# A change to a kernel

A Trainium2 kernel in Tile. Each change is traced through the code before it is run; then its result is given, and at the end why.

## The inputs

From the reference program:

~~~python
D_MODEL = 1024
BATCH = 1
SEQ = 512
DEPTH = 1
PLE_DIM = 256
RMS_EPS = 1e-6
ROPE_THETA = 10000.0
RET_HEADS = 8
RET_DK = D_MODEL // RET_HEADS
RET_DV = 2 * RET_DK
RET_CHUNK = 128
RET_QK_W = RET_HEADS * RET_DK
RET_V_W = RET_HEADS * RET_DV
NSA_HEADS = 16
NSA_GROUPS = 2
NSA_HPG = NSA_HEADS // NSA_GROUPS
NSA_DH = 64
NSA_Q_W = NSA_HEADS * NSA_DH
NSA_KV_W = NSA_GROUPS * NSA_DH
NSA_GATE_W = 3 * NSA_HEADS
CMP_LEN = 32
CMP_STRIDE = 16
CMP_HIDDEN = 256
SEL_BLOCK = 64
SEL_TOPN = 8
WINDOW = 512
NSA_QBLOCK = 64
FORCE_SCORE = 1e6
NEG_INF = -1e30
MLP_HIDDEN = 4 * D_MODEL
IN_SPLITS = [RET_QK_W, RET_QK_W, RET_V_W, RET_V_W, NSA_Q_W] + [NSA_KV_W] * 6 + [NSA_GATE_W]
D_IN = sum(IN_SPLITS)
kernel_name = "hybrid_retention_nsa_gated_block"
_drawn_inputs = setup_inputs
def setup_inputs(seed: int = 0) -> dict:
    key = jax.random.key(seed)
    ks = jax.random.split(key, 24)
    nrm = lambda k, shape, fan_in: jax.random.normal(k, shape, jnp.float32) * (fan_in ** -0.5)
    gain = lambda k, shape: 1.0 + 0.02 * jax.random.normal(k, shape, jnp.float32)
    L = DEPTH
    offs = jax.random.randint(ks[2], (BATCH, 1), 0, 1024, dtype=jnp.int32)
    return {
        "x": jax.random.normal(ks[0], (BATCH, SEQ, D_MODEL), jnp.float32),
        "p": jax.random.normal(ks[1], (DEPTH, BATCH, SEQ, PLE_DIM), jnp.float32),
        "positions": offs + jnp.arange(SEQ, dtype=jnp.int32)[None, :],
        "norm_mix_g": gain(ks[3], (L, D_MODEL)),
        "w_in": nrm(ks[4], (L, D_MODEL, D_IN), D_MODEL),
        "ret_gn_g": gain(ks[5], (L, RET_V_W)),
        "w_ret_o": nrm(ks[6], (L, RET_V_W, D_MODEL), RET_V_W),
        "cmp_pe_k": 0.1 * jax.random.normal(ks[7], (L, CMP_LEN, NSA_DH), jnp.float32),
        "cmp_k_w1": nrm(ks[8], (L, CMP_LEN * NSA_DH, CMP_HIDDEN), CMP_LEN * NSA_DH),
        "cmp_k_w2": nrm(ks[9], (L, CMP_HIDDEN, NSA_DH), CMP_HIDDEN),
        "cmp_pe_v": 0.1 * jax.random.normal(ks[10], (L, CMP_LEN, NSA_DH), jnp.float32),
        "cmp_v_w1": nrm(ks[11], (L, CMP_LEN * NSA_DH, CMP_HIDDEN), CMP_LEN * NSA_DH),
        "cmp_v_w2": nrm(ks[12], (L, CMP_HIDDEN, NSA_DH), CMP_HIDDEN),
        "w_nsa_o": nrm(ks[13], (L, NSA_Q_W, D_MODEL), NSA_Q_W),
        "w_merge_gate": nrm(ks[14], (L, D_MODEL, 2 * D_MODEL), D_MODEL),
        "w_out": nrm(ks[15], (L, D_MODEL, D_MODEL), D_MODEL),
        "norm_mlp_g": gain(ks[16], (L, D_MODEL)),
        "w_mlp_up": nrm(ks[17], (L, D_MODEL, MLP_HIDDEN), D_MODEL),
        "w_mlp_down": nrm(ks[18], (L, MLP_HIDDEN, D_MODEL), MLP_HIDDEN),
        "norm_ple_g": gain(ks[19], (L, D_MODEL)),
        "w_ple_gate": nrm(ks[20], (L, D_MODEL, D_MODEL), D_MODEL),
        "w_ple_proj": nrm(ks[21], (L, PLE_DIM, D_MODEL), PLE_DIM),
        "norm_final_g": gain(ks[22], (D_MODEL,)),
    }
def setup_inputs(seed=0):
    import zlib
    import numpy as np
    out = dict(_drawn_inputs(seed))
    spreads = {}
    factors = {'norm_mix_g': 4.362,
     'ret_gn_g': 8.0,
     'cmp_pe_k': 22.559,
     'cmp_pe_v': 30.16,
     'norm_mlp_g': 12.611,
     'norm_ple_g': 200.0,
     'norm_final_g': 22.487,
     'w_ple_gate': 21.688,
     'p': 8.0,
     'w_ple_proj': 8.0}
    for name, (base, spread) in spreads.items():
        noise = np.random.default_rng([zlib.crc32(name.encode()), seed]).standard_normal(out[name].shape)
        drawn = base * np.exp(spread * noise) if base else spread * noise
        out[name] = __import__('jax').numpy.asarray(drawn.astype(out[name].dtype))
    for name, factor in factors.items():
        out[name] = (out[name] * factor).astype(out[name].dtype)
    return out
~~~

## The kernel

This version passes the check below. Parts that the changes do not touch are left out, as marked.

~~~python
from contextlib import ExitStack
import numpy as np
import concourse.bass as bass
import concourse.tile as tile
from concourse import mybir
F32 = mybir.dt.float32
F32R = mybir.dt.float32r
I32 = mybir.dt.int32
AF = mybir.ActivationFunctionType
ALU = mybir.AluOpType
AX = mybir.AxisListType
PSUM = bass.MemoryType.PSUM
P = 128
S = 512
# ... lines 15 to 17 left out
NQ = 4
# ... lines 19 to 31 left out
class Piece:
    def __init__(self, src, n=1024, width=512, keep=None, mark=0):
        self.src, self.n, self.width = src, n, width
        self.keep, self.mark = keep, mark
        self.raw, self.hi, self.lo = None, {}, {}
        self.other = ()
        self.first = None
    def load(self, sp):
        if isinstance(self.src, list):
            for i, x in enumerate(self.src):
                w = self.n // len(self.src)
                sp.dma_start(self.raw[:, i * w : (i + 1) * w], x)
        else:
            sp.dma_start(self.raw, self.src)
    def parts(self, c0=0, c1=None):
        return [(self, i) for i in range(c0 // self.width, -(-(c1 or self.n) // self.width))] if self.width else [(self, 0)]
    def cols(self, c0, c1):
        i = c0 // self.width
        c = slice(c0 - i * self.width, c1 - i * self.width)
        return self.hi[i][:, c], self.lo[i][:, c]
class Item:
    def __init__(self, cost, pe=None, post=None, parts=(), look=None, apart=False, eager=False):
        self.cost, self.pe, self.post, self.parts = cost, pe, post, tuple(parts)
        self.apart = apart
        self.eager = eager
        self.look = (4 - len(self.parts) if self.parts else 0) if look is None else look
def weave(a, b):
    ta, tb = sum(i.cost for i in a) or 1, sum(i.cost for i in b) or 1
# ... lines 60 to 72 left out
        self.take, self.give = tuple(take), tuple(give)
        self.end = None
def arrange(ops, rings):
# ... lines 76 to 78 left out
    slot, out = {}, []
    ops = list(ops)
    while ops:
        best = None
        for i, op in enumerate(ops):
# ... lines 84 to 100 left out
        t, _, i = best
# ... lines 102 to 113 left out
def _layer_kernel(ctx, tc, a, out):
# ... lines 115 to 118 left out
    P_ = {}
    def open_(name, **kw):
        g = tc.tile_pool(name=name, reuse_waits="tile", **kw)
        P_[name] = g.__enter__()
# ... lines 123 to 128 left out
    wp = open_("wp", bufs=2)
    sm = open_("sm", bufs=2)
    dram = open_("dram", bufs=1, space=bass.MemoryType.DRAM)
    psp = open_("psp", bufs=1, space=PSUM)
    def bank(tag, shape=(P, S)):
        return psp.tile(list(shape), F32, tag=tag, name="ps_" + tag, bufs={"s": 2, "t": 2}.get(tag, 1))
# ... lines 135 to 138 left out
    def issue(p):
        if p.keep:
            if p.raw is None:
                p.raw = P_[p.keep].tile([P, p.n], F32, name=f"raw_{p.keep}_{p.mark}")
# ... lines 143 to 146 left out
            p.raw = wp.tile([P, p.n], F32, tag="raw", name="raw", bufs=3)
# ... lines 148 to 150 left out
    def part_tile(p, i, c, tag):
        if p.keep:
            return P_[p.keep].tile([P, c.stop - c.start], F32R, name=f"{tag}_{p.keep}_{p.mark}_{i}")
        if p.first is not None and (p.first + i) % 6 > 3:
            return P_["ew"].tile([P, c.stop - c.start], F32R, tag=tag, name=tag, bufs=2)
        return wp.tile([P, c.stop - c.start], F32R, tag=tag, name=tag, bufs=4)
    def split_part(p, i, low=True, eng=dve):
# ... lines 158 to 166 left out
        if low and i not in p.lo:
            p.lo[i] = part_tile(p, i, c, "lo")
            eng.tensor_tensor(p.lo[i], p.raw[:, c], p.hi[i].bitcast(F32), op=ALU.subtract)
# ... lines 170 to 177 left out
    def run(items):
        for it in items:
            order.extend(it.parts)
        for p, _ in order:
# ... lines 182 to 184 left out
        for it in items:
            for _ in it.parts:
                if not it.apart:
                    split(n, eng=pool if order[n][1] in order[n][0].other else dve)
                n += 1
            if it.pe:
                it.pe()
            for p, _ in it.parts:
                if not p.width and not p.keep:
                    used(p)
            if it.post and it.eager:
                it.post()
            ahead, j = it.look, n
            while ahead and j < len(order) and (order[j][0].raw is not None or order[j][0].keep):
                ahead -= bool(order[j][0].width)
                split(j, ahead > 0, pool if order[j][1] in order[j][0].other else dve)
                j += 1
            if it.pe and it.cost > 0.25:
                for fn in [deferred.pop(0) for _ in range(len(deferred))]:
                    fn()
            if it.post and not it.eager:
                it.post()
    def mm3(ps, sh, sl, mh, ml, first, last, again=False):
        pe.matmul(ps, sh, mh, start=first, stop=False, skip_group_check=again)
        pe.matmul(ps, sh, ml, start=False, stop=False, skip_group_check=again)
        pe.matmul(ps, sl, mh, start=False, stop=last, skip_group_check=again)
    def dense(tag, pieces, xs, post, nsub=2, off=0):
# ... lines 212 to 214 left out
        its, seen = [], set()
        for part in np.array_split(np.arange(nk), nsub):
            mine = [mats[i] for i in part]
            new = []
            for p, c, _ in mine:
# ... lines 220 to 229 left out
            fin = (lambda: post(st["ps"])) if part[-1] == nk - 1 else None
# ... lines 231 to 253 left out
    def parts(pool_, t, tag, name, late=False, **kw):
# ... lines 255 to 257 left out
        low = lambda: dve.tensor_tensor(lo, t, hi.bitcast(F32), op=ALU.subtract)
# ... lines 259 to 263 left out
    T = {"blk": {}}
# ... lines 265 to 274 left out
    for name in ("w_mlp_up", "w_mlp_down"):
        wb[name] = a[name].rearrange("(q i) k (j c) -> i j q k c", i=2, j=2)
        sums[name] = {x: dram.tile([16, P, S], F32, name=f"{x}_{name}") for x in ("s1", "s2", "s3", "s4")}
    def sum_steps(chunks):
        copies, adds = [], {}
        for c, (name, q0) in enumerate(chunks):
            q = slice(q0, q0 + 2)
            w = lambda i, j: wb[name][i, j, q].rearrange("q k c -> k q c")
            t = {x: v[q].rearrange("q k c -> k q c") for x, v in sums[name].items()}
            copies.append([(t["s1"], w(1, 1)), (t["s3"], w(0, 0)), (t["s2"], w(0, 0)), (t["s4"], w(0, 1))])
            for l, level in enumerate(([("s1", w(1, 0)), ("s3", w(1, 0))], [("s2", t["s1"])], [("s4", t["s2"])])):
                adds.setdefault(c + l, []).extend((t[x], src) for x, src in level)
        return [[lambda x=x: act.dma_start(*x) for x in g] for g in copies], [[lambda x=x: pool.dma_start(*x, accum_op=ALU.add, max_dma_last_dim=4 * S) for x in adds[n]] for n in sorted(adds)]
    def token_rstd(accs, tag, where="t"):
        def sums():
            ps = bank(where)
            for t in range(NQ):
                for i, acc in enumerate(accs):
                    pe.matmul(ps[:, 2 * t : 2 * t + 2], T[acc][:, t * P : (t + 1) * P], ones[:, 0:2], start=i == 0, stop=i == len(accs) - 1)
            T["ss"] = ps
        def after():
            v = sm.tile([P, NQ], F32, tag=tag + "v", name="v")
            dve.tensor_scalar(v, T["ss"][:, 0 : 2 * NQ].rearrange("p (t o) -> p t o", o=2)[:, :, 0], 1.0 / D, EPS, op0=ALU.mult, op1=ALU.add)
            T[tag] = rsqrt(v, NQ, tag)
        return Item(0.3, sums, after)
# ... lines 300 to 305 left out
    items = []
    add = items.append
    def tables():
        H = S // 2
        def angles():
            ang, kk, kh = T["tb"] = [*(P_["n1"].tile([P, S], F32, name=f"tb{i}") for i in range(2)), P_["nx"].tile([P, S], F32, tag="nr1", name="tb2")]
            dve.tensor_copy(kk[:, 0:H], T["pos_i"])
            for i, ci in enumerate((C_INVN, C_INVR)):
                dve.tensor_scalar_mul(ang[:, i * H : (i + 1) * H], kk[:, 0:H], cst[:, ci : ci + 1])
            dve.tensor_scalar(kk, ang, float(1.0 / (2 * np.pi)), MAGIC, op0=ALU.mult, op1=ALU.add)
            dve.tensor_scalar_add(kk, kk, -MAGIC)
        def turns_():
# ... lines 318 to 320 left out
            dve.tensor_tensor(kk, kk, kh, op=ALU.subtract)
# ... lines 322 to 329 left out
        def ends(n, name, cs, o):
            ang, kk, _ = T["tb"]
            s_ = slice(n * H, n * H + H)
            r_ = slice(64 * o, 64 * o + 64)
            for i in range(2):
                x_ = slice(64 * i, 64 * i + 64)
                c_ = slice(H * i, H * i + H)
# ... lines 337 to 340 left out
        return [Item(0, None, f) for f in (angles, turns_, lambda: folded(0), lambda: folded(1), *(lambda x=x, o=o: ends(*x, o) for x in ((0, "n", C_SGNN), (1, "r", C_SGNR)) for o in range(2)))]
# ... lines 342 to 345 left out
    w_pp = [Piece(a["w_ple_proj"][i]) for i in range(2)]
    NV = 304
    w_nv = [Piece(a["w_nvg"][:, 3 * c : min(3 * c + 3, KT), :].rearrange("p k n -> p (k n)"), NV * min(3, KT - 3 * c), NV) for c in range(3)]
# ... lines 349 to 394 left out
    for nh in range(2):
        for t in range(NQ):
# ... lines 397 to 416 left out
            if (nh, t) == (0, 3):
                bc = over_partitions("n0", lambda: T["rb"])
                add(token_rstd(("acc", "acc_b"), "n0"))
            elif (nh, t) == (1, 1):
                add(bc)
    def make_h(k):
        if k < KT:
            t = T["ht", k] = P_["a0"].tile([P, S], F32, tag="ht", name="ht", bufs=3)
            dve.scalar_tensor_tensor(t, T["xT"][:, k, :], gains[:, G_MIX + k : G_MIX + k + 1], T["rb"], op0=ALU.mult, op1=ALU.mult)
            act.activation(T["h"][k][0], t, AF.Copy)
        if k:
            dve.tensor_tensor(T["h"][k - 1][1], T["ht", k - 1], T["h"][k - 1][0].bitcast(F32), op=ALU.subtract)
# ... lines 429 to 433 left out
    def rope_nsa(ps, scale=1.0, add=True):
        t1 = P_["nx"].tile([P, S], F32, tag="nr1", name="nr1")
        t2 = P_["nx"].tile([P, S], F32, tag="nr2", name="nr2")
        dve.stream_shuffle(t2, ps, HALF_SHUFFLE)
        dve.scalar_tensor_tensor(t1, ps, scale, T["cos_n"], op0=ALU.mult, op1=ALU.mult)
        dve.scalar_tensor_tensor(t2, t2, scale, T["sin_n"], op0=ALU.mult, op1=ALU.mult)
        if not add:
            return t1, t2
        pool.tensor_tensor(t1, t1, t2, op=ALU.add)
        return t1
    def post_nv():
        vcat = T["vcat"]
        for t in range(NQ):
# ... lines 447 to 450 left out
            dve.tensor_tensor(vcat[:, :, :, t, 64:128], vv, vcat[:, :, :, t, 0:64].bitcast(F32), op=ALU.subtract)
        dve.tensor_scalar(gate, gate, 0.5, 0.5, op0=ALU.mult, op1=ALU.add)
    for k in range(KT):
        add(Item(0, None, lambda k=k: make_h(k + 2) if k + 2 <= KT else None))
# ... lines 455 to 462 left out
    def cmp_start():
        n1 = open_("n1", bufs=1)
        T["dup"] = [n1.tile([P, 2, S], F32, name=f"dup{i}") for i in range(2)]
        T["pes"] = n1.tile([P, 2, 16], F32, name="pes")
        T["w2"] = n1.tile([P, 2, 2, 128], F32, name="w2")
        sp.dma_start(T["pes"], a["cmp_pe"])
        sp.dma_start(T["w2"], a["cmp_w2"])
        T["mask"] = n1.tile([P, 256], F32, tag="gl1", name="mask")
# ... lines 471 to 476 left out
    w_cmp = [[Piece(a["cmp_w1"][i, c], width=0, keep="oret") for c in range(4)] for i in range(2)]
    def load_cmp(i, c):
        p = w_cmp[i][c]
        p.raw = T["o_ret"][:, 2 * c : 2 * c + 2, :].rearrange("p a b -> p (a b)")
        sp.dma_start(p.raw, p.src)
    def blocks(i, groups=(0, 1)):
        if 0 in groups:
            T["blk"][i] = P_["n1"].tile([P, 16, 64], F32, tag="blk", name="blk")
# ... lines 485 to 506 left out
    def post_key(br):
# ... lines 508 to 510 left out
        def take(t1):
            for g in range(2):
# ... lines 513 to 516 left out
                d2 = T["kc2"][g][:, 32:].rearrange("p (b r j) -> p b r j", b=NQ, r=2)[:, :, br, :]
                act.activation(d1[r_], src, AF.Copy)
                act.activation(d1[o_], src, AF.Copy)
                pool.tensor_tensor(d2[r_], src, d1[r_].bitcast(F32), op=ALU.subtract)
                pool.tensor_tensor(d2[o_], src, d1[r_].bitcast(F32), op=ALU.subtract)
        return post
    vc = dense("t", [Piece(a["w_nsa"][1])], hs, post_vc)
    kc = dense("s", [Piece(a["w_nsa"][0])], hs, post_kc)
    ks = dense("d", [Piece(a["w_nsa"][2])], hs, post_key(0))
    kw = dense("v", [Piece(a["w_nsa"][3])], hs, post_key(1))
    def compress(i):
        w1 = w_cmp[i]
        st = {}
        its = []
        for c2 in range(2):
            def go(c2=c2):
                if c2 == 0:
                    st["pc"] = bank("st"[i])
                for c in (2 * c2, 2 * c2 + 1):
                    for j in range(4):
                        jj = 4 * c + j
                        r0 = 64 * (j % 2)
                        pe.matmul(st["pc"][r0 : r0 + 62, 0:256], T["blk"][i][:, jj, 0:62], w1[c].raw[:, j * 256 : (j + 1) * 256], start=jj < 2, stop=jj >= 14)
            def post(c2=c2):
# ... lines 541 to 545 left out
                n1 = P_["n1"]
                pc = st["pcs"] = n1.tile([64, 256], F32, tag="pcs", name="pcs")
                act.activation(pc[0:62], st["pc"][64:126, 0:256], AF.Copy)
                dve.tensor_tensor(pc[0:62], pc[0:62], st["pc"][0:62, 0:256], op=ALU.add)
                pc = pc[0:62]
                sq = st["sq"] = n1.tile([64, 256], F32, tag="gl1", name="gl1")
                act.activation(sq[0:62], pc, AF.Square)
                dve.tensor_scalar(sq[0:62], sq[0:62], 0.044715, 1.0, op0=ALU.mult, op1=ALU.add)
                dve.tensor_tensor(sq[0:62], sq[0:62], pc, op=ALU.mult)
            its.append(Item(1.8, go, post, w1[2 * c2].parts() + w1[2 * c2 + 1].parts(), eager=True))
        def gelu():
            sq = st["sq"]
            gl = st["gl"] = P_["n1"].tile([64, 256], F32, tag="gl2", name="gl2")
# ... lines 559 to 565 left out
        def turned():
            st["ht"] = P_["n1"].tile([P, 2, 64], F32, tag="ht", name="ht")
            dve.tensor_copy(st["ht"][:, :, 0:62], st["pt"][:, :, 0:62])
        its.append(Item(0.3, turn, turned))
        def second():
            p2 = st["p2"] = bank("st"[i], (P, 2, 64))
            ht = st["ht"]
            if i == 0:
                for k in range(2):
                    pe.matmul(p2[:, 0, 0:62], T["w2"][:, 0, k, :], ht[:, k, 0:62], start=k == 0, stop=k == 1)
            else:
                for g in range(2):
                    for k in range(2):
                        pe.matmul(p2[0:31, g, :], ht[:, k, 31 * g : 31 * g + 31], T["w2"][:, 1, k, 0:64], start=k == 0, stop=k == 1)
        def store():
            p2 = st["p2"]
            if i == 0:
                for g in range(2):
# ... lines 584 to 586 left out
                    dve.scalar_tensor_tensor(k2[:, 0:31], p2[:, 0, c], 0.0625, k1[:, 0:31].bitcast(F32), op0=ALU.mult, op1=ALU.subtract)
                    act.activation(k1[:, 31:32], ones[:, 0:1], AF.Copy, scale=0.0)
                    act.activation(k2[:, 31:32], ones[:, 0:1], AF.Copy, scale=0.0)
            else:
# ... lines 591 to 593 left out
                dve.scalar_tensor_tensor(vcmp[0:31, :, 64:128], p2[0:31], 0.5, vcmp[0:31, :, 0:64].bitcast(F32), op0=ALU.mult, op1=ALU.subtract)
# ... lines 595 to 602 left out
    R = [dict() for _ in range(NH)]
    def rope_ret(h, which):
        def post(ps):
            rw = P_["rw"]
            t1 = rw.tile([P, S], F32, tag="t1", name="rope1")
            t2 = rw.tile([P, S], F32, tag="t2", name="rope2")
            cos, sin = T["cos_r"], T["sin_r"]
            dve.tensor_tensor(t1, ps, cos, op=ALU.mult)
            dve.tensor_tensor(t2[0:64], ps[64:128], sin[64:128], op=ALU.mult)
            dve.tensor_tensor(t2[64:128], ps[0:64], sin[0:64], op=ALU.mult)
            dve.tensor_tensor(t1, t1, t2, op=ALU.add)
            R[h][which] = parts(rw, t1, "r" + which, "r" + which, late=True)
        return post
    def head_dense(h):
        its = []
# ... lines 618 to 620 left out
        for e in range(2):
# ... lines 622 to 625 left out
            its += dense("dv"[e], [Piece(a["w_ret_qkg"][h, 2 + e])], hs, post_g)
        wv = [Piece(a["w_ret_v"][h, c]) for c in range(2)]
        def post_v():
# ... lines 629 to 633 left out
            def low():
                for i in range(2):
                    o2 = slice(2 * i, 2 * i + 2)
                    dve.tensor_tensor(vl[:, o2, :], R[h]["pv"][i], vh[:, o2, :].bitcast(F32), op=ALU.subtract)
# ... lines 638 to 651 left out
        its += dense("t", [Piece(a["w_ret_qkg"][h, 0])], hs, rope_ret(h, "q"))
        its += dense("t", [Piece(a["w_ret_qkg"][h, 1])], hs, rope_ret(h, "k"))
        return its
    def head_core(h):
        r = R[h]
        r["in"] = []
        its = []
        def inner(m2):
            def go():
                r["pi"] = [bank("t"), bank("t")]
                for i in range(2):
                    mb = 2 * m2 + i
# ... lines 664 to 666 left out
            def post():
                for i in range(2):
                    mb = 2 * m2 + i
# ... lines 670 to 683 left out
        def post():
# ... lines 685 to 694 left out
            on = r["on"] = P_["rw"].tile([P, NQ, 256], F32, tag="on", name="on")
            def normed():
                for nb in range(NQ):
                    dve.tensor_scalar(on[:, nb, :], po[:, nb, :], mv[:, nb, 0:1], rs[:, nb : nb + 1], op0=ALU.subtract, op1=ALU.mult)
# ... lines 699 to 705 left out
        def gated():
            r["ret"] = []
            for e in range(2):
# ... lines 709 to 714 left out
                defer(lambda lo=lo, hi=hi, t=t: dve.scalar_tensor_tensor(lo, t, 0.5, hi.bitcast(F32), op0=ALU.mult, op1=ALU.subtract))
                r["ret"].append((hi, lo))
        its.append(Item(0.9, turn, gated, eager=h == NH - 1))
        return its
    def ret_out(pr):
        its = []
        for n2 in range(KT // 2):
            p = Piece(a["w_ret_o"][pr, n2])
# ... lines 723 to 732 left out
    def mixed(dense_items, core_items, at=(2, 4, 5, 8)):
        o, core, n = [], dict(zip(at, core_items)), 0
        for it in dense_items:
            o.append(it)
            if it.cost > 2:
# ... lines 738 to 747 left out
    items += [vc[0], tb[0], vc[1], Item(0, lambda: close("a0")), Item(0, ret_start), tb[1], v0[0], tb[2], v0[1], tb[3], v0[2], tb[4], b1[0]]
    items += [v0[3], tb[5], b1[1], Item(0, None, round_consts), kc[0], tb[6], kc[1], tb[7], ks[0], c1[0], ks[1], kw[0], c1[1], kw[1], c1[2], b0[0]]
    items += [sil0, g0[0], b0[1], g0[1], c1[3], g0[2], c0[0], g0[3], c1[4], c0[1], qk0[0], c0[2], qk0[1], c0[3], qk0[2], qk0[3], c0[4]]
    chunks = [(name, 4 * qt + i) for qt in range(NQ) for name in wb for i in (0, 2)]
# ... lines 752 to 756 left out
    def among(its, steps):
        o, n = [], 0
        for i, it in enumerate(its):
            o.append(it)
            while n < len(steps) * (i + 1) // len(its):
                o.append(Item(0, None, steps[n]))
                n += 1
        return o
    for h in range(1, NH):
        its = among(mixed(head_dense(h), head_core(h - 1)), folds_[len(folds_) * (h - 1) // 6 : len(folds_) * h // 6])
        if h == 1:
            its.append(Item(0, lambda: close("n1")))
        items += its
        if h % 2 == 0:
            items += ret_out(h // 2 - 1)
    q_cat = [None] * 4
    def q_rope(quad, pr, ps):
        st = {}
        def turn():
            st["t"], st["t2"] = rope_nsa(ps(), add=False)
        def both():
            pool.tensor_tensor(st["t"], st["t"], st["t2"], op=ALU.add)
# ... lines 779 to 784 left out
        def lo():
            for o in range(2):
# ... lines 787 to 789 left out
                pool.tensor_tensor(qc[o_], st["t"][r_], qc[r_].bitcast(F32), op=ALU.subtract)
        return turn, both, hi, lo
    def q_items(i, tag):
# ... lines 793 to 797 left out
        return dense(tag, [Piece(a["w_nsa"][4 + i])], hs, post)
    add(Item(0, lambda: open_("q", bufs=2)))
    items += mixed(sum((q_items(i, "dvdt"[i]) for i in range(4)), []), head_core(NH - 1), (2, 3, 4, 7))
    add(Item(0, lambda: close("rw")))
    items += ret_out(3)
# ... lines 803 to 811 left out
    class Unit:
        def __init__(self, quad, qt):
            self.quad, self.qt, self.g = quad, qt, quad // 2
            self.qs = slice(qt * P, (qt + 1) * P)
            self.nk = (qt + 1) * P
            self.blocks = [(kb, br) for kb in range(qt + 1) for br in range(2)]
            if qt == 3:
                self.spans, self.base = [(0, 512, 32), (512, 1024, 544)], 0
            else:
                self.spans, self.base = [(224, 512, 0)] + ([(512, 512 + 256 * qt, 288)] if qt else []), 256
            self.t, self.pt = {}, {}
        def begin(self):
# ... lines 824 to 827 left out
            self.pr = aw.tile([P, 4, 2, self.nk], F32, tag=f"pr{self.qt}", name="pr")
            self.s = {}
        def scores(self, j):
            qc = q_cat[self.quad]
            k1, k2 = T["kc1"][self.g], T["kc2"][self.g]
            if j == 0:
                self.begin()
                if self.qt == 3:
                    self.pc = bank("t", (P, 4, 32))
                    for i in range(4):
                        pe.matmul(self.pc[:, i, :], qc[:, i, self.qs], k1[:, 0:32], start=True, stop=False)
                        pe.matmul(self.pc[:, i, :], qc[:, i, self.qs], k2[:, 0:32], start=False, stop=True)
            s = self.s[j] = bank("s", (P, 2 * S))
            dg = self.base + 256 * self.qt
            for lo, hi, kcol in self.spans:
                n = hi - lo
                diag = lo <= dg < hi
                pe.matmul(s[:, lo:hi], qc[:, j, self.qs], k1[:, kcol : kcol + n], start=True, stop=False)
                pe.matmul(s[:, lo:hi], qc[:, j, self.qs], k2[:, kcol : kcol + n], start=False, stop=not diag)
                if diag:
                    pe.matmul(s[:, dg : dg + 256], ident_r, mask_r, start=False, stop=True)
        def seen(self, j):
            return self.s[j][:, self.base : self.base + 256 * (self.qt + 1)].rearrange("p (b r j) -> p r b j", r=2, j=P)
        def maxima(self, j):
            cadd = cst[:, C_CADD + 32 * self.qt : C_CADD + 32 * self.qt + 32]
            dve.tensor_reduce(self.nm[:, j, :], self.seen(j), axis=AX.XY, op=ALU.max, negate=True)
            if self.qt < 3:
                dve.tensor_tensor(self.sc[:, j, :], self.s[j][:, 224:256], cadd, op=ALU.add)
            elif j == 0:
                dve.tensor_tensor(self.sc, self.pc, cadd.unsqueeze(1).broadcast_to([P, 4, 32]), op=ALU.add)
# ... lines 858 to 866 left out
        def cmp_shift(self):
            cm = P_["aw"].tile([P, 4], F32, tag="cm", name="cm", bufs=2)
            dve.tensor_reduce(cm, self.sc, axis=AX.X, op=ALU.max)
            dve.tensor_tensor(self.sc, self.sc, cm.unsqueeze(2).broadcast_to([P, 4, 32]), op=ALU.subtract)
# ... lines 871 to 877 left out
        def gated(self):
            sc, rr = self.sc, self.rr
            gv = gate[:, self.qt, :].rearrange("p (b h) -> p h b", b=3)[:, 4 * self.quad : 4 * self.quad + 4, :]
            pool.tensor_tensor(rr, rr, gv, op=ALU.mult)
            if self.qt == 0:
# ... lines 883 to 894 left out
        def low_c(self):
            dve.tensor_tensor(T["pch"][32:64], self.ptc[0:32], T["pch"][0:32].bitcast(F32), op=ALU.subtract)
# ... lines 897 to 908 left out
        def low(self, i):
            lo = P_["aw"].tile([P, S], F32R, tag="ptl", name="ptl", bufs=2)
            dve.tensor_tensor(lo, self.t[i], self.pt[i][0].bitcast(F32), op=ALU.subtract)
# ... lines 912 to 921 left out
        def take_sum(self):
            of = T["nsa"][self.quad][:, :, self.qs]
# ... lines 924 to 927 left out
        def ops(self, index, q_ready, before):
# ... lines 929 to 933 left out
            qt, nb = self.qt, len(self.blocks)
            cols = sum(hi - lo for lo, hi, _ in self.spans)
            tag = f"pr{qt}"
            s, mx, ex = [], [], []
            for j in range(4):
                first = j == 0
                s.append(op("pe", cols / 1200 + 0.11 + 0.85 * (first and qt == 3), lambda j=j: self.scores(j), q_ready + s[-1:],
                            take=["s"] + [tag] * first + ["t"] * (first and qt == 3)))
                mx.append(op("dve", 0.07 + self.nk / 480 + (0.1 if qt < 3 else 0.2 * first), lambda j=j: self.maxima(j), s[-1:],
                             give=[("t", s[0])] * (first and qt == 3)))
# ... lines 944 to 953 left out
            first, t = last, tc_
# ... lines 955 to 960 left out
            op("dve", 0.67, self.take_sum, [low], give=[("ol", low), ("v", first)])
            return out, s, t
    def fill_ops(p, prio, post):
# ... lines 964 to 968 left out
        raw = op("dma", 3.5, None, take=["raw"])
# ... lines 970 to 974 left out
        for k, it in enumerate(dense("d", [p], hs, lambda ps: st.update(ps=ps), 8)):
            i = k // 4
            last = op("pe", 0.65, it, [los[i], last], take=["d"] * (k == 0), give=[("hi", his[i]), ("lo", los[i])] * (k % 4 == 3))
            if k == 0:
                first = last
        post(op, lambda: st["ps"], last, first)
        return out
    def gate_ret(n, prio):
        o = lambda: T["o_ret"][:, n, :]
        def post(op, ps, last, first):
            th = op("act", 0.48, lambda: act.activation(ps(), ps(), AF.Tanh, scale=0.5), [last])
            op("dve", 0.66, lambda: dve.scalar_tensor_tensor(o(), ps(), 1.0, o(), op0=ALU.add, op1=ALU.mult), [th], give=[("d", first)])
        return fill_ops(Piece(a["w_merge_gate"][n]), prio, post)
    th = {}
    def gate_nsa(n, prio):
# ... lines 990 to 992 left out
        def post(op, ps, last, first):
            op("act", 0.48, lambda: tanh(ps), [last], give=[("d", first)])
        return fill_ops(Piece(a["w_merge_gate"][8 + n]), prio, post)
    q_done = {0: [], 1: [], 2: [], 3: []}
    q_taken = {}
    def q_fill(i, prio):
        quad, pr = i // 2, i % 2
        def post(op, ps, last, first):
            rope, both, hi, lo = q_rope(quad, pr, ps)
            r = op("dve", 2.0, rope, [last], take=["nr"], give=[("d", first)])
# ... lines 1003 to 1007 left out
        return fill_ops(Piece(a["w_nsa"][4 + i]), prio, post)
    units = [Unit(quad, qt) for quad in range(4) for qt in (0, 3, 2, 1)]
    fill = [gate_ret(n, at) for n, at in enumerate((6.5, 18, 7.5, 18, 11, 1.5, 15.5, 1))]
    fill += [gate_nsa(n, at) for n, at in enumerate((15, 10, -2))]
    fill += [q_fill(4 + n, at) for n, at in enumerate((-1.5, 4.5, 4.5, 8.5))]
    for quad in (0, 1):
        q_taken[quad] = Op("dma", 0.0, None, take=["q"])
    ops = [q_taken[0], q_taken[1]] + sum(fill, [])
    scored, turned = {}, None
    for i, u in enumerate(units):
# ... lines 1018 to 1020 left out
    for quad, s_ in scored.items():
        ops.append(Op("dma", 0.0, None, s_, give=[("q", q_taken[quad])]))
    rings = {"s": 2, "t": 2, "v": 1, "d": 1, "pth": 2, "ptl": 2, "pch": 1, "ol": 1, "raw": 3, "hi": 4, "lo": 4, "nr": 1, "q": 2}
    rings.update({f"pr{qt}": 1 for qt in range(NQ)})
    ops = arrange(ops, rings)
    copies2 = sum(copies2, [])
    every = len(ops) // (len(copies2) + 2)
    for i, op in enumerate(ops):
# ... lines 1029 to 1038 left out
    adds2 = sum(adds2, [])
    merge_at = len(items)
# ... lines 1041 to 1056 left out
    def gate_items(n):
# ... lines 1058 to 1060 left out
        return dense(next_bank(), [Piece(a["w_merge_gate"][8 + n])], hs, post)
    def merge_items(n):
        def post_m(ps):
# ... lines 1064 to 1069 left out
            dve.scalar_tensor_tensor(lo, t, 0.5, hi.bitcast(F32), op0=ALU.mult, op1=ALU.subtract)
            ms.append((hi, lo))
        return dense(next_bank(), [Piece(a["w_nsa_o"][n])], (lambda: T["nsa_p"], KT), post_m)
    for q, it in enumerate(gate_items(3) + gate_items(3 + 1)):
        items += [it, Item(0, None, lambda q=q: nsa_parts(q))]
    for n in range(KT):
        items += merge_items(n)
        if n + 3 + 2 < KT:
            items += gate_items(n + 3 + 2)
    def out_start():
# ... lines 1080 to 1089 left out
        open_("ew", bufs=2, side="right")
    add(Item(0, out_start))
    SEVEN = ("x00", "x10", "x11", "t1", "t2", "t3", "t4")
    def seventh(x, k, of="gt"):
# ... lines 1094 to 1097 left out
    def taken(x, k, v, sign=1.0, of="gt"):
        hi, lo = seventh(x, k, of)
        act.activation(hi, v, AF.Copy, scale=sign)
        if sign == 1.0:
            defer(lambda: dve.tensor_tensor(lo, v, hi.bitcast(F32), op=ALU.subtract))
        else:
            defer(lambda: dve.scalar_tensor_tensor(lo, v, sign, hi.bitcast(F32), op0=ALU.mult, op1=ALU.subtract))
    def combined(n, g):
        x = T["x1"][n]
        H = S // 2
        k = n % 4
        if n < 4:
            t = T["gf32"][k] = P_["gp"].tile([P, S], F32, name=f"gf{k}")
            act.activation(t, x, AF.Copy, scale=gains[:, g + n : g + n + 1])
            taken("x00", k, t[:, :H])
            def differ():
                d = T["gd", k] = P_["gp"].tile([P, H], F32, name=f"gd{k}")
                dve.tensor_tensor(d, t[:, :H], t[:, H:], op=ALU.subtract)
                taken("t1", k, d)
            differ()
            return
        t = P_["ew"].tile([P, S], F32, tag="t1", name="gf")
        act.activation(t, x, AF.Copy, scale=gains[:, g + n : g + n + 1])
        t0, d = T["gf32"][k], T["gd", k]
        taken("x10", k, t[:, :H])
        taken("x11", k, t[:, H:])
        pool.tensor_tensor(d, d, t[:, H:], op=ALU.add)
        pool.tensor_tensor(t0[:, H:], t[:, H:], t0[:, H:], op=ALU.subtract)
        pool.tensor_tensor(t0[:, :H], d, t[:, :H], op=ALU.subtract)
        def rest():
            taken("t2", k, d, -1.0)
            taken("t3", k, t0[:, H:])
            taken("t4", k, t0[:, :H])
        defer(rest)
    def gained(n, g, acc, mlp=False):
        x = T["x1"][n]
        if mlp:
            combined(n, g)
        else:
            hi, lo = T["gx"][n]
            gc = gains[:, g + n : g + n + 1]
            act.activation(hi, x, AF.Copy, scale=gc)
            defer(lambda: dve.scalar_tensor_tensor(lo, x, gc, hi.bitcast(F32), op0=ALU.mult, op1=ALU.subtract))
        if n == 0:
            T[acc] = P_["ew"].tile([P, S], F32, tag="acc" if mlp else "acc2", name="acc", bufs=2 if mlp else 1)
            act.activation(T[acc], x, AF.Square)
        else:
            sq = P_["ew"].tile([P, S], F32, tag="sq" if mlp else "sq2", name="sq", bufs=2)
            act.activation(sq, x, AF.Square)
            dve.tensor_tensor(T[acc], T[acc], sq, op=ALU.add)
    for n in range(KT):
        def load_x(n=n):
            T["xs", n] = P_["ew"].tile([P, S], F32, tag="xs", name="xs")
            sp.dma_start(T["xs", n], a["xT"][:, n, :])
        def post_x(ps, n=n):
            dve.tensor_tensor(T["x1"][n], ps, T["xs", n], op=ALU.add)
            defer(lambda: gained(n, G_MLP, "acc1", True))
        add(Item(0, load_x))
        items += dense(next_bank(), [Piece(a["w_out"][n])], (lambda: ms, KT), post_x)
    H = S // 2
    class Pair:
        def __init__(self, name, q):
            self.q = q
            w, t = wb[name], sums[name]
            self.w = {"m1": w[0, 0, q], "m2": w[0, 1, q], "p4": w[1, 1, q], "p5": t["s1"][q], "p6": t["s2"][q], "p7": t["s3"][q], "p3": t["s4"][q]}
        def product(self, name, piece, col):
            ps_, x, first = {"p5": ("b", "t1", True), "m1": ("a", "x00", True), "m2": ("c", "x10", True), "p6": ("a", "t2", False), "p3": ("b", "x11", False),
                             "p7": ("a", "t3", False), "p4": ("a", "t4", False)}[name]
            def go():
                if first:
                    tag = {"a": "dv"[self.q % 2], "b": "t", "c": "s"}[ps_]
                    setattr(self, ps_, bank(tag, (P, H)))
                ps = getattr(self, ps_)
                for k in range(4):
                    mm3(ps, *piece.cols(col + k * P, col + k * P + P), *seventh(x, k, self.of), first and k == 0, k == 3, not first)
            return Item(1.4, go, getattr(self, "after_" + name), piece.parts(col, col + S), 5)
        def after_p5(self):
            self.s5 = P_["ew"].tile([P, H], F32, tag="sq", name="s5")
            act.activation(self.s5, self.b, AF.Copy)
        def after_m1(self):
            self.s = P_["ew"].tile([P, S], F32, tag="xs", name="s12")
            act.activation(self.s[:, :H], self.a, AF.Copy)
        def after_m2(self):
            self.r0 = P_["ew"].tile([P, S], F32, tag="t1", name="r0")
            dve.tensor_tensor(self.r0[:, :H], self.c, self.s[:, :H], op=ALU.add)
        def after_p6(self):
            act.activation(self.s[:, H:], self.a, AF.Copy)
        def after_p3(self):
            dve.tensor_tensor(self.r0[:, H:], self.b, self.s[:, H:], op=ALU.add)
            self.row0()
        def after_p7(self):
            self.r1 = P_["ew"].tile([P, S], F32, tag="acc", name="r1")
            dve.tensor_tensor(self.r1[:, H:], self.a, self.s5, op=ALU.add)
            self.half1()
        def after_p4(self):
            self.row1()
    class Up(Pair):
        of = "gt"
        def row0(self):
            k, r0 = self.q % 4, self.r0
            d = self.d = P_["ew"].tile([P, H], F32, tag="hd", name="hd", bufs=2)
            if k == 0:
                hid_start()
            dve.scalar_tensor_tensor(r0, r0, 0.0, r0, op0=ALU.max, op1=ALU.mult)
            pool.tensor_tensor(d, r0[:, :H], r0[:, H:], op=ALU.subtract)
            taken("x00", k, r0[:, :H], of="ht")
            defer(lambda: taken("t1", k, d, of="ht"))
        def half1(self):
            n = self.r1[:, H:]
            dve.scalar_tensor_tensor(n, n, 0.0, n, op0=ALU.min, op1=ALU.mult)
            taken("x11", self.q % 4, n, of="ht")
        def row1(self):
            k, d, r0, r1 = self.q % 4, self.d, self.r0, self.r1
            act.activation(r1[:, :H], self.a, AF.Copy)
            dve.scalar_tensor_tensor(r1[:, :H], r1[:, :H], 0.0, r1[:, :H], op0=ALU.min, op1=ALU.mult)
            taken("x10", k, r1[:, :H], of="ht")
            d2 = P_["ew"].tile([P, H], F32, tag="hd", name="hd", bufs=2)
            pool.tensor_tensor(d2, d, r1[:, H:], op=ALU.add)
            pool.tensor_tensor(r0[:, H:], r1[:, H:], r0[:, H:], op=ALU.subtract)
            pool.tensor_tensor(r0[:, :H], d2, r1[:, :H], op=ALU.subtract)
            def rest():
                taken("t2", k, d2, -1.0, "ht")
                taken("t3", k, r0[:, H:], of="ht")
                taken("t4", k, r0[:, :H], of="ht")
            defer(lambda: defer(rest))
    def hid_start():
        T["ht"] = {(i, k): [P_["hid"].tile([P, S if i < 3 else H], F32R, tag=f"h{x}{i}{k}", name="ht") for x in "hl"] for k in range(4) for i in range(4)}
    class Down(Pair):
        of = "ht"
        def added(self, n, r, op):
            dve.tensor_tensor(r, r, T["rb2"], op=ALU.mult)
            x = T["x1"][n]
            dve.tensor_tensor(x, x, r, op=op)
            if self.q // 4 == NQ - 1:
                defer(lambda: gained(n, G_PLE, "acc2"))
        def row0(self):
            self.added(2 * (self.q % 4), self.r0, ALU.add)
        def half1(self):
            pass
# ... lines 1237 to 1257 stand in the diff
        return it
    def mlp_start():
        close("gp", "mp", "oret")
        fp = open_("fp", bufs=1)
        T["gf"] = fp.tile([P, D], F32, name="gf")
        T["ss2"] = fp.tile([P, NQ, 3], F32, name="ss2")
        open_("hid", bufs=1)
    def gx_start():
        T["gx"] = [tuple(P_["xp"].tile([P, S], F32R, tag=f"gt{x}{i % 4}{i // 4}", name="gx") for x in "hl") for i in range(KT)]
    def load_pp():
        xp = P_["xp"]
        free = [f"gt{x}{i}{k}" for k in (2, 3) for i in range(4) for x in "hl"]
        T["x2"] = [xp.tile([P, S], F32R, tag=free[i], name="x2t").bitcast(F32) for i in range(8)]
        T["pp8"] = [xp.tile([P, S], F32R, tag=free[8 + i], name="ppx").bitcast(F32) for i in range(8)]
    def one_pp(i):
        if i < 8:
            sp.dma_start(T["pp8"][i], pp_dram[:, i // 2, i % 2 * S : i % 2 * S + S])
        else:
            sp.dma_start(T["gf"], a["norm_final_g"].broadcast_to([P, D]))
    def x2(t, c0, c1):
        i = c0 // S
        return T["x2"][2 * t + i][:, c0 - i * S : c1 - i * S]
    def pp(t, c0, c1):
# ... lines 1281 to 1298 stand in the diff
        open_("fw", bufs=1)
        for p in w_pg[1]:
            issue(p)
    add(Item(0, ple_start))
    def turn_x(t, f2):
        f = slice(f2 * S, (f2 + 1) * S)
        def go():
            T["xt"] = bank("t")
            for k in range(4):
                pe.transpose(T["xt"][:, k * P : (k + 1) * P], T["x1"][4 * f2 + k][:, t * P : (t + 1) * P], ident)
        return Item(0.44, go, lambda: dve.tensor_tensor(x2(t, f.start, f.stop), T["xt"], pp(t, f.start, f.stop), op=ALU.add))
    def rhalf():
        T["rh"] = sm.tile([P, NQ], F32, tag="rh", name="rh")
        dve.tensor_scalar_mul(T["rh"], T["n2"], 0.5)
    pw = {}
    def finish(t, c0, c1, ps, col, gained_=True):
        f = slice(c0, c1)
        x = lambda: x2(t, c0, c1)
        st = {}
        def gate_():
            st["th"] = P_["ew"].tile([P, S], F32, tag="t1", name="pth")
            act.activation(st["th"][:, : c1 - c0], ps(), AF.Tanh, scale=T["rh"][:, t : t + 1])
        def take():
            th = st["th"][:, : c1 - c0]
            dve.tensor_tensor(th, th, pp(t, c0, c1), op=ALU.mult)
            dve.tensor_tensor(x(), x(), th, op=ALU.add)
        def square():
            sq = P_["ew"].tile([P, S], F32, tag="sq", name="sq")
            act.activation(sq[:, : c1 - c0], x(), AF.Square, accum_out=T["ss2"][:, t, col : col + 1])
            if gained_:
                pool.tensor_tensor(x(), x(), T["gf"][:, f], op=ALU.mult)
        return gate_, take, square
    def deliver(t, cols):
        st = {}
        def factors():
            ss = T["ss2"][:, t, :]
            v = sm.tile([P, 1], F32, tag="fv", name="fv")
            dve.tensor_scalar(v, ss[:, 0:1], 1.0 / D, EPS, op0=ALU.mult, op1=ALU.add)
            for c in range(1, cols):
                dve.scalar_tensor_tensor(v, ss[:, c : c + 1], 1.0 / D, v, op0=ALU.mult, op1=ALU.add)
            st["r"] = rsqrt(v, 1, "fn")
        def scaled():
            r = st["r"]
            if t < 2:
                o = P_["fw"].tile([P, D], F32, tag="o", name="o", bufs=2)
                o0, o1 = (o[:, i * S : i * S + S] for i in range(2))
            else:
                o0, o1 = (P_["ew"].tile([P, S], F32, tag=("xs", "acc")[t - 2], name="o") for _ in range(2))
            rows = slice(t * P, (t + 1) * P)
            act.activation(o0, x2(t, 0, S), AF.Copy, scale=r[:, 0:1])
            (act if cols == 3 else sp).dma_start(out[rows, 0:S], o0)
            if cols == 3:
                c = S + S // 2
                dve.tensor_scalar_mul(o1[:, : S // 2], x2(t, S, c), r[:, 0:1])
                dve.scalar_tensor_tensor(o1[:, S // 2 :], x2(t, c, D), r[:, 0:1], T["gf"][:, c:], op0=ALU.mult, op1=ALU.mult)
            else:
                dve.tensor_scalar_mul(o1, x2(t, S, D), r[:, 0:1])
            sp.dma_start(out[rows, S:], o1)
        return factors, scaled
    w_pg = [[Piece(a["w_ple_gate"][nh, c], keep="fw" if nh else None, mark=c) for c in range(4)] for nh in range(2)]
    def ple(nh, t, k, ps, c0=0, c1=S):
        kk = k % 2
        w = w_pg[nh][k // 2].cols(kk * S + c0, kk * S + c1)
        mm3(ps[:, : c1 - c0], T["gx"][k][0][:, t * P : (t + 1) * P], T["gx"][k][1][:, t * P : (t + 1) * P], *w, k == 0, k == KT - 1)
    first = []
    for k in range(KT):
        for t in range(NQ):
            def go(k=k, t=t):
                if k == t == 0:
                    for i, x in enumerate(("d", "v", "s", "s")):
                        pw[0, i] = bank(x)
                ple(0, t, k, pw[0, t])
            first.append(Item(0.65, go, None, [(w_pg[0][k // 2], k % 2)] if t == 0 else ()))
            if k > 1 and t % 2:
                first.append(Item(0.0, None, lambda i=2 * (k - 2) + t // 2: split_part(w_pg[1][i // 2], i % 2, True, pool)) if 2 * (k - 2) + t // 2 < 8 else Item(0))
    turns = [turn_x(t, f2) for f2 in range(2) for t in range(NQ)]
    items += weave(first[:16], turns[:4])
    items += [token_rstd(("acc2",), "n2"), Item(0, None, rhalf)]
    items += weave(first[16:], turns[4:])
    behind = []
# ... lines 1379 to 1384 left out
    for t in range(NQ):
        for c0, c1 in ([(0, S)] if t < NQ - 1 else [(0, S // 2), (S // 2, S)]):
            for k2 in range(4):
# ... lines 1388 to 1393 left out
                for _ in range(2):
# ... lines 1395 to 1405 left out
    items += [Item(0, None, f) for f in [*behind, *scaled]]
    run(items)
    close("fw", "fp", "ew", "xp", "psp", "dram", "sm", "wp", "const")
# ... lines 1409 to 1414 left out
def _constants():
# ... lines 1416 to 1420 left out
    for qt in range(NQ):
        seen = 16 * n[None, :] + 31 <= (qt * P + i)[:, None]
        c[:, C_CADD + 32 * qt : C_CADD + 32 * qt + 32] = np.where(seen, 0.0, NEG)
        if qt == 0:
# ... lines 1425 to 1437 left out
def layout(x, p, positions, norm_mix_g, w_in, ret_gn_g, w_ret_o, cmp_pe_k, cmp_k_w1, cmp_k_w2, cmp_pe_v, cmp_v_w1, cmp_v_w2,
           w_nsa_o, w_merge_gate, w_out, norm_mlp_g, w_mlp_up, w_mlp_down, norm_ple_g, w_ple_gate, w_ple_proj, norm_final_g):
# ... lines 1440 to 1442 left out
    rq, rk, rv, rg, nq, kc, vc, ksl, vsl, kw, vw, ng = (w[:, s:e] for s, e in zip(col[:-1], col[1:]))
# ... lines 1444 to 1457 left out
    return {
# ... lines 1459 to 1477 left out
        "w_mlp_up": _tiles(w_mlp_up[0])[0],
        "w_mlp_down": _tiles(w_mlp_down[0]).reshape(NQ * KT, P, NQ, 2, P).transpose(0, 1, 3, 2, 4).reshape(NQ * KT, P, D),
# ... lines 1480 to 1482 left out
def kernel(**inputs):
# ... lines 1484 to 1487 left out
    for name, v in layout(**{k: np.asarray(v) for k, v in inputs.items()}).items():
        v = np.ascontiguousarray(v)
        arrays[f"in_{name}_dram"] = v
        aps[name] = nc.dram_tensor(f"in_{name}_dram", v.shape, mybir.dt.from_np(v.dtype), kind="ExternalInput").ap()
    out = nc.dram_tensor("out_0_dram", (S, D), F32, kind="ExternalOutput").ap()
# ... lines 1493 to 1496 left out
~~~

## The check

Each version is built for the chip and then run in the instruction-level simulator with its race detector on. The run must end, and the outputs must be finite and agree with the reference within bounds. A version can fail by a data race, a semaphore race, a deadlock, NaN or inf, wrong values, a read of memory that it has not written, or a refusal by the build. The simulator fills memory that was never written with NaN and refuses most reads of bytes that still belong to an earlier tile. Tile gives a tile its slot at its first write; tiles of one tag take their slots in the order in which the code first writes them, while other ready work may be reordered; a deadlock over slots is found when the kernel is built.

## Change 1, to the kernel above

~~~diff
--- before.py
+++ after.py
@@ -1237,21 +1237,28 @@
         def row1(self):
             act.activation(self.r1[:, :H], self.a, AF.Copy)
             self.added(2 * (self.q % 4) + 1, self.r1, ALU.subtract)
-    def seven(kind, name, qt):
+    def steps_of(kind, name, qt):
         qs = [kind(name, 4 * qt + i) for i in range(4)]
         order_ = [("p5", 0), ("m1", 0), ("p5", 1), ("m1", 1), ("m2", 0)] if kind is Up else [("m1", 0), ("p5", 0), ("m1", 1), ("p5", 1), ("m2", 0)]
         for i in range(2):
             order_ += [("p6", i)] + [("m1", i + 1)] * (i > 0) + [("p3", i), ("p7", i), ("p5", i + 2), ("m2", i + 1), ("p4", i)]
-        order_ += [("p6", 2), ("m1", 3), ("p3", 2), ("m2", 3), ("p7", 2), ("p6", 3), ("p4", 2), ("p7", 3), ("p3", 3), ("p4", 3)]
+        order_ += [("p6", 2), ("m1", 3), ("p3", 2), ("m2", 3), ("p6", 3), ("p7", 2), ("p3", 3), ("p4", 2), ("p7", 3), ("p4", 3)]
         assert len(set(order_)) == len(order_) == 28
         pooled = {(x, i) for x in ("m2", "p3") for i in range(4)} | ({("p7", 3)} if kind is Up else {("m1", 0), ("m1", 1)})
+        return [(qs[i], x, (x, i) in pooled) for x, i in order_]
+    def mlp():
+        flat, ends = [], []
+        for qt in range(NQ):
+            for kind, name in ((Up, "w_mlp_up"), (Down, "w_mlp_down")):
+                more = steps_of(kind, name, qt)
+                flat = flat[:-1] + more[:1] + flat[-1:] + more[1:] if flat else more
+                ends.append(len(flat))
         out_ = []
-        for i in range(0, 28, 2):
-            pc = Piece([qs[q].w[x] for x, q in order_[i : i + 2]])
-            pc.first, T["part"] = T["part"], T["part"] + 2
-            pc.other = {c for c in range(2) if order_[i + c] in pooled}
-            out_ += [qs[q].product(x, pc, c * S) for c, (x, q) in enumerate(order_[i : i + 2])]
-        return out_
+        for i in range(0, len(flat), 2):
+            pc = Piece([pair.w[x] for pair, x, _ in flat[i : i + 2]])
+            pc.first, pc.other = i, {c for c in range(2) if flat[i + c][2]}
+            out_ += [flat[i + c][0].product(flat[i + c][1], pc, c * S) for c in range(2)]
+        return [out_[i:j] for i, j in zip([0] + ends, ends)]
     def over_squared():
         it = over_partitions("n1", lambda: T["rb2"], "s")
         it.post = lambda: act.activation(T["rb2"], T["bc"], AF.Square)
@@ -1281,18 +1288,13 @@
         i = c0 // S
         return T["pp8"][2 * t + i][:, c0 - i * S : c1 - i * S]
     add(Item(0, mlp_start))
-    T["part"] = 0
-    u0 = seven(Up, "w_mlp_up", 0)
-    items += u0[:8] + [token_rstd(("acc1",), "n1", "s")] + u0[8:14] + [over_squared()] + u0[14:]
-    items += seven(Down, "w_mlp_down", 0)
-    items += seven(Up, "w_mlp_up", 1)
+    st_ = mlp()
+    items += st_[0][:8] + [token_rstd(("acc1",), "n1", "s")] + st_[0][8:14] + [over_squared()] + st_[0][14:] + st_[1] + st_[2]
     items[merge_at:] = among(items[merge_at:], adds2)
-    items += seven(Down, "w_mlp_down", 1)
-    for qt in (2, 3):
-        items += seven(Up, "w_mlp_up", qt)
-        dn = seven(Down, "w_mlp_down", qt)
-        items += [*dn[:4], Item(0, gx_start), Item(0, load_pp), *among(dn[4:], [lambda i=i: one_pp(i) for i in range(9)])] if qt == 3 else dn
-    for it in items[-6:]:
+    items += sum(st_[3:7], [])
+    dn = st_[7]
+    items += [*dn[:4], Item(0, gx_start), Item(0, load_pp), *among(dn[4:], [lambda i=i: one_pp(i) for i in range(9)])]
+    for it in dn[-6:]:
         it.look = 3
     def ple_start():
         close("hid")
~~~

### Trace

1. The hunks in order.
 - `seven` becomes `steps_of`. The tail of `order_` changes from `p7 2, p6 3, p4 2, p7 3, p3 3, p4 3` to `p6 3, p7 2, p3 3, p4 2, p7 3, p4 3`. This touches PSUM tags d, v and t, and `ew` tags sq, xs, t1, acc and hd.
 - `mlp()` joins eight segments and swaps the last step of each with the first of the next. It then forms `Piece` pairs over the flat list, with `pc.first = i` in place of `T["part"]`.
 - The placement of `token_rstd`, `over_squared`, `adds2`, `gx_start`, `load_pp` and `one_pp` is rewritten over `st_`.
 - `look = 3` goes to `dn[-6:]` instead of `items[-6:]`.

2. Positions by hand for Up, qt 0: 0 p5 0, 1 m1 0, 2 p5 1, 3 m1 1, 4 m2 0, 5 p6 0, 6 p3 0, 7 p7 0, 8 p5 2, 9 m2 1, 10 p4 0, 11 p6 1, 12 m1 2, 13 p3 1, 14 p7 1, 15 p5 3, 16 m2 2, 17 p4 1, 18 p6 2, 19 m1 3, 20 p3 2, 21 m2 3, 22 p6 3, 23 p7 2, 24 p3 3, 25 p4 2, 26 p7 3. Then 27 is Down `m1 0` and 28 is Up `p4 3`. The set still has 28 entries, so the assert holds.

3. PSUM accumulators under the new tail. `a` uses `"dv"[self.q % 2]`, one buffer each. Does `m1 3` at 19 take v while q 1 still needs it? The last use of q 1 is `p4 1` at 17, so v is free. Down `m1 0` at 27 takes d after `p4 2` at 25, and Up q 3 keeps v until 28. Down `m1 1` is at 30, after 28. For `b`, tag t has two buffers: `p5 2` at 8 follows `p3 0` at 6, `p5 3` at 15 follows `p3 1` at 13, and Down `p5 0` at 29 follows `p3 2` at 20. Each `m1` is still copied out before its `p6`, and `p7` and `p4` still follow `p6`. The banks close.

4. Are operands written before Down reads them? `m1 0` at 27 reads x00 for k = 0..3. For k = 3, the hi comes in the post of 24 and the lo is deferred to item 25, so both precede 27. t1 for k = 3 has hi at 25 and lo at 26, and `p5 0` reads it at 29. x10 for k = 3 has hi after 28 and lo at 29, and `m2 0` reads it at 32. `rest` for k = 3 is nested twice: it is queued at 29, runs at 30 and its lows come at 31, before `p6 0` at 33. All close.

5. `ht` reallocation. `hid_start()` runs in `row0` when k == 0, that is after an Up `p3 0`. The delayed Down `p4 3` sits directly after the next Up's `p5 0`, five steps before that `p3 0`, so it still reads the old `T["ht"]`. For the last quarter, the delayed Up `p4 3` is `dn[0]`, traced before `gx_start` and `load_pp`, which follow `dn[:4]`. No gt tile is taken early.

6. `ew` slots, two of each.
 - xs: Down `m1 0` at 27 is the third allocation after those at 12 and 19. It needs the q 2 tile, last read at 20.
 - sq: `s5` of q 2 is read at 23 and that of q 3 at 26. Down `p5 0` allocates at 29.
 - t1: `r0` of q 3 at 21 needs that of q 1, whose `p4` is at 17, `rest` at 19 and lows at 20. Down's `r0` at 32 needs that of q 2, whose lows come at 28.
 - acc: `r1` of q 2 at 23 and of q 3 at 26 replace those of q 0 and q 1, both finished by 20.
These close.

7. hd, the remaining tag in `Up`. Two kinds of tile share it:
 - `d = self.d = P_["ew"].tile([P, H], F32, tag="hd", name="hd", bufs=2)` in `row0`, first written by the Pool subtract after `p3`;
 - `d2 = P_["ew"].tile([P, H], F32, tag="hd", name="hd", bufs=2)` in `row1`, first written by `pool.tensor_tensor(d2, d, r1[:, H:], op=ALU.add)` after `p4`.
So `d` of q is held until the add after `p4 q`, because that add reads it.
First trips: d(0) at 6 takes slot A and d2(0) at 10 takes B. d(1) at 13 takes A, whose d(0) was last read at 10. d2(1) at 17 takes B, since d2(0) was read by `rest` at 12 and its lows at 13.
Middle: d(2) at 20 takes A, since d(1) was last read at 17.

8. Does the new tail keep this pattern? `p3 3` at 24 now comes before `p4 2` at 25. d(3) is written after 24 and takes B, whose d2(1) ended with the lows at 20. Now A holds d(2) and B holds d(3). After 25, `row1` for q 2 needs a third slot for d2(2). d(2) cannot be released first: the instruction that writes d2(2) is the one that reads d(2), as `d`. d(3) cannot be released first either: its last reader is the add after `p4 3`, at 28, which writes d2(3), a still later tile of the same tag. Tiles of one tag are first written in code order, so d2(2) must get its slot before d2(3). The write of d2(2) waits for a release that depends on itself or on a successor.

9. Could the old tail have met the same thing, which would mean the count is wrong? There `p4 2` was at 24 and `p3 3` at 26. d2(2) took B from d2(1). d(3) took A, because d(2) had its last read at 24. d2(3) at 27 took B, since d2(2) had its `rest` at 26 and its lows at 27 before the post. Two slots sufficed exactly, so the count agrees with the passing kernel and only the moved `p3 3` breaks it.

10. Could scheduling rescue it? The data dependence d(2) → d2(2) is within one instruction, and `bufs=2` is explicit. Reordering ready work frees neither slot: d(3)'s write is earlier in tag order than d2(2)'s, so it cannot be put after it. This happens in the first Up segment and again for each quarter.

11. Remaining places, briefly.
 - Pieces: each source is a [128, 512] AP, `pc.first = i` counts by two over the whole list as `T["part"]` did, and the hi/lo pool pattern is the same.
 - `adds2` lies over the same number of items, 28 * 3 + 2 MLP items after the earlier ones. Only the first step of each later segment loads one piece sooner. Which chunks `adds2` covers is in lines left out.
 - `dn[-6:]` gives six products the smaller look-ahead, which takes no further slots.

12. Weighing. Banks, operand order, ht and gt reuse and the other `ew` tags close. The hd ring does not: d(2), d(3) and d2(2) must be live together in two slots, on every schedule, from the first Up quarter. The forecast is a slot deadlock, found when the kernel is built, ahead of any numerical result.

Verdict before the run: it deadlocks (chance of passing: 4 in 100).

### Result

The version deadlocked.

~~~text
DeadlockException: Deadlock detected!
Tile hd_9382 (needed by I-9383, InstTensorTensor from kernel.py::1215) is waiting for a slot of tag 'hd' (without tag= or offset=, a tile's tag is its name) of pool 'ew' (bufs=2); all of that tag's slots are held by hd_9266, hd_9354.
Tile raw_9424 (needed by I-9425, InstDMACopy from kernel.py::43) is waiting for a slot of tag 'raw' (without tag= or offset=, a tile's tag is its name) of pool 'wp' (bufs=3); all of that tag's slots are held by raw_9285, raw_9327, raw_9372.
Tile ps_v_9484 (needed by I-9485, InstMatmult from kernel.py::208) is waiting for a slot of tag 'v' of pool 'psp' (bufs=1); all of that tag's slots are held by ps_v_9221.
If the tiles on a line above must be live at the same time, raise bufs= for their tag or give some of them another tag.
  line 1495, in kernel: with tile.TileContext(nc) as tc:
~~~

## Trying a fix

Step 8 found this fault. `hd_9382`, needed at line 1215, is `d2` of q 2; `hd_9266` and `hd_9354` are `d` of q 2 and q 3. The repair must run `p4 2` before `p3 3`, while keeping `p3 3` early enough for Down's `m1 0` at 27.

~~~diff
--- before.py
+++ after.py
@@ -1243,5 +1243,5 @@
         for i in range(2):
             order_ += [("p6", i)] + [("m1", i + 1)] * (i > 0) + [("p3", i), ("p7", i), ("p5", i + 2), ("m2", i + 1), ("p4", i)]
-        order_ += [("p6", 2), ("m1", 3), ("p3", 2), ("m2", 3), ("p6", 3), ("p7", 2), ("p3", 3), ("p4", 2), ("p7", 3), ("p4", 3)]
+        order_ += [("p6", 2), ("m1", 3), ("p3", 2), ("m2", 3), ("p6", 3), ("p7", 2), ("p4", 2), ("p3", 3), ("p7", 3), ("p4", 3)]
         assert len(set(order_)) == len(order_) == 28
         pooled = {(x, i) for x in ("m2", "p3") for i in range(4)} | ({("p7", 3)} if kind is Up else {("m1", 0), ("m1", 1)})
~~~

`d2` of q 2 takes the second slot at 24 and ends the use of `d` of q 2, whose slot `d` of q 3 takes at 25. The lows of `d2` end at 27, before `d2` of q 3 at 28. x00 for k = 3 has its low at 26, just before `m1 0` at 27. No buffer is added. The remaining risk is the order of the earlier sum loads against `adds2`, which rests on left-out lines and seems small. Chance of passing: 87 in 100.

The patched version passed the check.

The pass confirms that `p4 2` before `p3 3` cures the fault for the check, in every segment, since all use `steps_of`; the patched version was not run on a chip. It adds no buffer and no ordering edge. The exchange was not the only possible repair, as "must" above has it: the message also offers more `bufs` for the tag or another tag for one of the tiles, and neither was tried. It gives up one exchange of the new tail, while `p3 3` moves from 24 to 25, still ahead of Down's `m1 0`. That the sum loads stay in order rested on left-out lines; the pass bears out the outcome, not that reading.

## Why change 1 failed

The deciding rule is that tiles of one tag are first written in code order, which the section on the check states of Tile. A slot held by a tile that the waiting write itself reads last cannot come free for that write.

Before the change, `p4 2` at 24 stood ahead of `p3 3` at 26. The last read of q 2's `d` was therefore over before q 3's `d` asked for a slot.

On a chip. The build stops while the instructions are being ordered, so no program exists and nothing reaches a chip.

The trace in hindsight. Step 8 decided it, with the slot run of step 7 and step 9's recount of the old tail.

False:
- Step 5, "five steps before that `p3 0`": across the first Down-to-Up seam, Down `p4 3` is at 56 and Up `p3 0` at 62, so six.
- Step 11, "Only the first step of each later segment loads one piece sooner": Up `p4 3` moves from the pair 26, 27 to the pair 28, 29, one piece later; inside the tail `p3 3` moves one pair earlier and `p7 3` one later.

Neither touches the cause. The chunks of `adds2` rest on left-out lines, as step 11 says. That the later quarters would deadlock on their own (step 10) was not run. The patched version keeps the joined segments and all of the new tail but one exchange, so its pass supports the closures of banks, operand order and the other `ew` tags.

To carry over. When a reordering moves one step's tile creation ahead of another's, rerun the slots of every tag those steps share. Look first at a new tile whose first write reads an older tile of the same tag.
